# A change to a kernel

A Trainium2 kernel in raw Bass. Each change is traced through the code before it is run; then its result is given, and at the end why.

## The inputs

From the reference program:

~~~python
D_MODEL = 2048
BATCH = 1
SEQ = 256
DEPTH = 2
PLE_DIM = 256
N_BRANCH = 3
BRANCH_W = D_MODEL // 2
W_A = BRANCH_W
S5_GROUP = 16
S5_GROUPS = W_A // S5_GROUP
S5_STATE = 64
S5_DT_MIN = 0.001
S5_DT_MAX = 0.1
W_B = BRANCH_W
HY_ORDER = 2
HY_EMB = 33
HY_FF = 64
HY_DECAY_TARGET = 0.01
HY_FAST_DECAY = 0.3
HY_SLOW_DECAY = 1.5
MLA_HEADS = BRANCH_W // 128
MLA_NOPE = 128
MLA_ROPE = 64
MLA_V = 128
MLA_Q_LORA = D_MODEL // 4
MLA_KV_LORA = D_MODEL // 4
W_C = MLA_HEADS * MLA_V
ROPE_BASE = 10000.0
Q_BLOCK = 128
LN_EPS = 1e-5
RMS_EPS = 1e-6
DEEPNORM_ALPHA = (2 * DEPTH) ** 0.25
DEEPNORM_BETA = (8 * DEPTH) ** -0.25
SPLIT_SIZES = (W_A, W_A, 3 * W_B, W_B, MLA_Q_LORA, MLA_KV_LORA, MLA_ROPE, W_C,
               N_BRANCH * D_MODEL, D_MODEL)
N_IN = sum(SPLIT_SIZES)
kernel_name = "hybrid_s5_hyena_mla_deepnorm_encoder"
~~~

The reference program's inputs, by name, type and shape:

~~~text
x: float32 [1, 256, 2048]
p: float32 [2, 1, 256, 256]
positions: int32 [1, 256]
w_in: float32 [2, 2048, 16448]
s5_lambda_re: float32 [2, 2, 64, 64]
s5_lambda_im: float32 [2, 2, 64, 64]
s5_log_dt: float32 [2, 2, 64]
s5_b_re: float32 [2, 2, 64, 64, 16]
s5_b_im: float32 [2, 2, 64, 64, 16]
s5_c_re: float32 [2, 2, 64, 16, 64]
s5_c_im: float32 [2, 2, 64, 16, 64]
s5_d: float32 [2, 1024]
s5_w_glu: float32 [2, 1024, 1024]
s5_b_glu: float32 [2, 1024]
hy_conv_w: float32 [2, 3, 3072]
hy_conv_b: float32 [2, 3072]
hy_w1: float32 [2, 33, 64]
hy_b1: float32 [2, 64]
hy_w2: float32 [2, 64, 64]
hy_b2: float32 [2, 64]
hy_freq: float32 [2, 2, 64]
hy_w3: float32 [2, 64, 4096]
hy_b3: float32 [2, 4096]
hy_bias: float32 [2, 2, 1024]
mla_q_norm: float32 [2, 512]
mla_w_uq: float32 [2, 512, 1536]
mla_kv_norm: float32 [2, 512]
mla_w_ukv: float32 [2, 512, 2048]
w_lift: float32 [2, 3, 1024, 2048]
w_out: float32 [2, 2048, 2048]
w_ple: float32 [2, 256, 2048]
ln_g: float32 [2, 2048]
ln_b: float32 [2, 2048]
~~~

## The kernel

This version passes the check below. Parts that the changes do not touch are left out, as marked.

~~~python
import math
from contextlib import ExitStack
import numpy as np
import concourse.bass as bass
from concourse import mybir
F32 = mybir.dt.float32
F32R = mybir.dt.float32r
I32 = mybir.dt.int32
ALU = mybir.AluOpType
ACT = mybir.ActivationFunctionType
AX = mybir.AxisListType.X
P = 128
T = 256
D = 2048
DT = D // P
DEPTH = 2
W = 1024
WT = W // P
HEADS = 8
LORA_T = 4
STATE = 64
DIRS = 2
PAIRS = 4
COLS = WT * DIRS * PAIRS
CHUNKS = 4
CW = 512
STEP = 4
HOPS = T // STEP
SEG = HOPS + 2
RING = 4
BLOCKS = 184
BLK = 2048
HALF = BLK // 2
GROUPS = 4
QUARTER = BLK // 4
HALVES = 2 * BLOCKS
ALPHA = (2 * DEPTH) ** 0.25
SCALE = 192 ** -0.5
MAGIC = 12582912.0
TWO_PI = 2 * math.pi
# ... lines 41 to 44 left out
PI_LOW = 3.1415925
LN2_1 = 0.693359375
LN2_2 = math.log(2) - LN2_1
HALF_PI = math.pi / 2
B_AX = 0
B_S5 = B_AX + 8
B_LIFT0 = B_S5 + 64
B_GLU = B_LIFT0 + 1
B_Q = B_GLU + 4
B_K = B_Q + 3
B_V = B_K + 2
B_LIFTA = B_V + 1
B_W3 = B_LIFTA + 24
B_LIFT = B_W3 + 1 - 24
B_PLE = B_LIFT + 72
B_OUT0 = B_PLE + 10
B_WPLE = B_OUT0 + 1
B_OUT = B_WPLE + 1
assert B_OUT + 16 == BLOCKS and all(b % 2 == 0 for b in (B_S5, B_LIFT0, B_LIFT, B_PLE, B_OUT0, B_OUT))
UNSPLIT = (11, 12, 14)
SPLITS = BLOCKS - UNSPLIT[2]
STAGES = ["ax", "s5", "glu", "mla", "lifta", "filt", "hy", "lift", "ple", "out"]
FILLS = {
# ... lines 68 to 78 left out
ZIN = 24 + WT
DVE_STEPS, DVE_S5_STEPS = 458, 23
ACT_STEPS, ACT_S5_STEPS = 8, 1
PER_LAYER = [sum(FILLS[s][b] for s in STAGES) for b in range(8)]
def nth(layer, stage, bank, n):
    before = sum(FILLS[s][bank] for s in STAGES[:STAGES.index(stage)])
    return layer * PER_LAYER[bank] + (before + 1) + n
def read_out(layer, stage, bank, n):
    return nth(layer, stage, bank, n) + 1
def columns(*parts):
    at, out = 0, {}
    for name, n in parts:
        out[name] = (at, at + n)
        at += n
    return out, at
LP, LP_N = columns(("lam_re", COLS), ("lam_im", COLS), ("log_dt", COLS), ("d4", WT * PAIRS), ("b_glu", WT),
# ... lines 95 to 97 left out
CP, CP_N = columns(("cos", 2 * T), ("sin", 2 * T), ("icos", 2 * T), ("isin", 2 * T), ("token4", HOPS),
# ... lines 99 to 101 left out
    def __init__(self, eng, sem, layer, per_layer):
        self.eng, self.sem, self.base, self.n, self.per = eng, sem, layer * per_layer, 0, per_layer
    def did(self, ins):
        ins.then_inc(self.sem, 1)
        self.n += 1
    def wait(self, back=0):
        self.eng.wait_ge(self.sem, self.base + (self.n - back))
    def enter(self, turn, per):
        self.outer = (self.base, self.n, per)
        self.base = self.base + (turn * per + self.n)
        self.n = 0
    def leave(self, turns):
        base, n, per = self.outer
        assert self.n == per, ("steps in a turn", self.n, per)
        self.base, self.n = base, n + turns * per
    def end(self):
        assert self.n == self.per, ("steps in a layer", self.n, self.per)
def trunk(nc, x, blocks, lp, bc, w1, w2, b3, decay, feats, pT, pos, consts, out):
    with ExitStack() as ctx:
        def sb(name, cols, parts=P, dt=F32):
            return ctx.enter_context(nc.sbuf_tensor(name, [parts, cols], dt))
        def sem(name):
            return ctx.enter_context(nc.semaphore(name))
        XH, XL = sb("XH", DT * T, dt=F32R), sb("XL", DT * T, dt=F32R)
        ring = sb("ring", RING * HALF)
        WH, WL = sb("WH", BLK, dt=F32R), sb("WL", BLK, dt=F32R)
        CON = sb("CON", CP_N)
        PAR = sb("PAR", LP_N)
        ROPE = sb("ROPE", 2 * T)
        NS = sb("NS", 16)[:]
        SM = sb("SM", 8)
        arena_at = nc.sbuf_base
        ARENA = nc.alloc_sbuf_tensor_at("ARENA", [P, 130 * T + T // 2], F32, offset=arena_at)
        def area(at, n):
            return ARENA[:, at * T:(at + n) * T]
        def parts(name, at, n):
            return nc.alloc_sbuf_tensor_at(name, [P, n * T], F32R, offset=arena_at + at * T * 4)[:]
        def group(buf, i):
            return buf[:, i * 4 * T:(i + 1) * 4 * T]
        def split(ap, n):
            return ap.rearrange("p (n w) -> p n w", n=n)
        def con(name):
            return CON[:, CP[name][0]:CP[name][1]]
        def par(name, j=0):
            return PAR[:, LP[name][0] + j:LP[name][0] + j + 1]
        slots = [ring[:, s * HALF:(s + 1) * HALF] for s in range(RING)]
        wh = [WH[:, q * QUARTER:(q + 1) * QUARTER] for q in range(4)]
        wl = [WL[:, q * QUARTER:(q + 1) * QUARTER] for q in range(4)]
        xh, xl = split(XH[:], DT), split(XL[:], DT)
        dft_cos, dft_sin = con("cos").rearrange("p (k f) -> p k f", k=2), con("sin").rearrange("p (k f) -> p k f", k=2)
        idft_cos, idft_sin = con("icos").rearrange("p (k f) -> p k f", k=2), con("isin").rearrange("p (k f) -> p k f", k=2)
        ident, ones, half_pi, token4 = con("ident"), con("ones"), con("half_pi"), con("token4")
        PROJ = area(1, 64)
        PROJt = split(PROJ, 64)
        U = area(65, 8)
        Ut = split(U, WT)
        BC_AT = 49 * T
        U4 = area(73, 8)
        T1, T2, V = area(65, 4), area(69, 4), area(81, 4)
        SP = area(85, 5)[:, 0:16 * SEG]
        TH, R4, RR = (area(85, 5)[:, 16 * SEG + i * COLS:16 * SEG + (i + 1) * COLS] for i in range(3))
        E, ET, F, M = area(90, 8), area(98, 4), area(102, 10), area(112, 4)
        CS, RT = area(116, 4), area(120, 2)
        LE, GT = area(122, 2), area(124, 3)[:, 0:COLS * 10]
        BK = ARENA[:, 126 * T + T // 2:130 * T + T // 2]
        Y4 = area(0, 1)
        UP = [(ET if m < 4 else BK)[:, m % 4 * T:(m % 4 + 1) * T] for m in range(WT)]
        SP0 = area(116, 3)
        LRAW, GRAW = area(65, 3)[:, 0:640], area(68, 3)[:, 0:640]
        PA, PB = area(71, 1), area(72, 1)
        YAH, YAL, SIG = parts("YAH", 73, 8), parts("YAL", 81, 8), area(89, 8)
        SQ = area(121, 8)
        RS = area(113, 2)
        PR = area(71, 2)
        ROT = area(65, 4)
        ROOTS = [area(117 + i, 1) for i in range(4)]
        PT = area(89, 4)
        KT, VV = area(93, 4), area(97, 8)
        QN, QR, QT, KN = area(105, 8), area(113, 4), area(117, 4), area(121, 8)
        YC = area(51, 8)
        BC = area(0, 24)
        HH, AB, ED, DEC, B3 = area(35, 8), area(121, 8), area(65, 8), area(25, 4), area(29, 2)
        FRE, FIM = area(89, 16), area(105, 16)
        ZT, YRE, YIM, TM = HH, ED, area(25, 8), AB
        H1, W1, W2, FE, ARG = area(0, 1), area(69, 1)[:, 0:P], area(69, 1)[:, P:2 * P], area(70, 1), [area(41, 1), area(42, 1), area(67, 1)]
        H2 = area(129, 1)
        YCH, YCL, YBH, YBL = parts("YCH", 89, 8), parts("YCL", 97, 8), parts("YBH", 105, 8), parts("YBL", 113, 8)
        MIXA = area(25, 16)
        MIX, PLE = area(73, 16), area(24, 16)
        PLEt = split(PLE, DT)
        GA, LM = split(area(65, 2), 2), split(area(67, 2), 2)
        PTI = area(45, 2)
        MIXH, MIXL = parts("MIXH", 89, 16), parts("MIXL", 105, 16)
        RES = area(0, 16)
        RESt = split(RES, DT)
        SQX = area(41, 16)
        MU, VA, ROOT, VA2 = (area(121 + i, 1) for i in range(4))
        def tiles(buf, at, n, w=T):
            return buf[:, at:at + n * w].rearrange("p (n w) -> p n w", w=w)
        bank = [ctx.enter_context(nc.psum_tensor(f"bank{b}", [P, CW], F32)) for b in range(8)]
        w_loaded = [sem(f"w_loaded{s}") for s in range(RING)]
        w_used = [sem(f"w_used{s}") for s in range(RING)]
        wh_ready = [sem(f"wh_ready{q}") for q in range(4)]
        parts_used = [sem(f"parts_used{q}") for q in range(4)]
        xh_ready, xl_ready = sem("xh_ready"), sem("xl_ready")
# ... lines 207 to 214 left out
        rope_arg, rope_abs, rope_ready = sem("rope_arg"), sem("rope_abs"), sem("rope_ready")
        half_angles, tanh_ready = sem("half_angles"), sem("tanh_ready")
        us_written, us_landed, u4_loaded = sem("us_written"), sem("us_landed"), sem("u4_loaded")
        e_ready, bk_ready, bk_used = sem("e_ready"), sem("bk_ready"), sem("bk_used")
        frac_ready, phase_ready = sem("frac_ready"), sem("phase_ready")
        f_ready, m_ready, s_ready = sem("f_ready"), sem("m_ready"), sem("s_ready")
        ys_written, y4_free, y_loaded = sem("ys_written"), sem("y4_free"), sem("y_loaded")
# ... lines 222 to 232 left out
        u_scratch = nc.dram_tensor("u_scratch", (DEPTH, WT, P, T), F32).ap()
        y_scratch = nc.dram_tensor("y_scratch", (WT, P, T), F32).ap()
        block = ctx.enter_context(nc.Block())
        def load_number(layer, block_, turn=0, per=0):
            return layer * (BLOCKS // 2) + (block_ // 2 + 1) + turn * (per // 2)
        def split_number(layer, block_, turn=0, per=0):
            skipped = 0 if block_ <= B_LIFT0 else UNSPLIT[0] if block_ < B_W3 else UNSPLIT[1] if block_ <= B_OUT0 else UNSPLIT[2]
            return layer * SPLITS + (block_ - skipped + 1) + turn * per
        def lift_a(k):
            return B_LIFTA + k if k else B_LIFT0
        def slot(block_, half):
            return block_ % 2 * 2 + half
        def raw(block_, q):
            s = slot(block_, q // 2)
            return slots[s][:, q % 2 * QUARTER:(q % 2 + 1) * QUARTER]
        def make_wh(act, half, layer, *which):
            act.wait_ge(w_loaded[slot(which[0], half)], load_number(layer, *which) * 16)
            for q in (2 * half, 2 * half + 1):
                act.wait_ge(parts_used[q], split_number(layer, *which))
                nc.scalar.activation(wh[q], raw(which[0], q), ACT.Copy).then_inc(wh_ready[q], 1)
        def make_wl_quarter(q, layer, *which):
            nc.vector.wait_ge(wh_ready[q], split_number(layer, *which))
            nc.vector.tensor_tensor(wl[q], raw(which[0], q), wh[q].bitcast(F32),
                                    ALU.subtract).then_inc(w_used[slot(which[0], q // 2)], 1)
        def make_wl(eng, vec, layer, *which, halves=(0, 1)):
            for half in halves:
                for q in (2 * half, 2 * half + 1):
                    eng.wait_ge(wh_ready[q], split_number(layer, *which))
                    vec.tensor_tensor(wl[q], raw(which[0], q), wh[q].bitcast(F32),
                                      ALU.subtract).then_inc(w_used[slot(which[0], half)], 1)
# ... lines 263 to 320 left out
        def round_phase(dve, st, src, k, r, last=None):
            v = nc.vector
            st.did(v.tensor_scalar(k, src, INV_2PI, MAGIC, ALU.mult, ALU.add)); st.wait()
            st.did(v.tensor_scalar(k, k, -MAGIC, None, ALU.add)); st.wait()
            st.did(v.scalar_tensor_tensor(out=r, in0=k, scalar=-PI_1, in1=src, op0=ALU.mult, op1=ALU.add)); st.wait()
            st.did(v.scalar_tensor_tensor(out=r, in0=k, scalar=-PI_2, in1=r, op0=ALU.mult, op1=ALU.add)); st.wait()
            st.did(v.scalar_tensor_tensor(out=r, in0=k, scalar=-PI_3, in1=r, op0=ALU.mult, op1=ALU.add)); st.wait()
            ins = v.tensor_scalar(r, r, PI_LOW, -PI_LOW, ALU.min, ALU.max)
            if last is not None:
                ins.then_inc(last, 1)
            else:
                st.did(ins); st.wait()
        @block.vector
        def _(dve):
# ... lines 335 to 341 left out
            with dve.Fori(0, DEPTH) as layer:
# ... lines 343 to 346 left out
                def inv_root(x, root, t, n):
                    dve.wait_ge(root_ready, layer * 3 + (n + 1))
                    st.did(v.reciprocal(root, root)); st.wait()
                    st.did(v.tensor_tensor(t, root, root, ALU.mult)); st.wait()
                    st.did(v.tensor_tensor(t, t, x, ALU.mult)); st.wait()
                    st.did(v.tensor_scalar(t, t, -0.5, 1.5, ALU.mult, ALU.add)); st.wait()
                    st.did(v.tensor_tensor(x, root, t, ALU.mult)); st.wait()
                make_wl(dve, v, layer, B_AX)
                for i in range(GROUPS):
                    dve.wait_ge(xh_ready, layer * GROUPS + (i + 1))
                    v.tensor_tensor(group(XL, i), group(RES, i), group(XH, i).bitcast(F32), ALU.subtract).then_inc(xl_ready, 1)
                dve.wait_ge(params_loaded, layer * 32 + 32)
                S = [SP0[:, i * COLS:(i + 1) * COLS] for i in range(12)]
# ... lines 360 to 374 left out
                st.did(v.tensor_scalar(S[4].bitcast(I32), k, 8388608.0, None, ALU.mult)); st.wait()
                st.did(v.tensor_tensor(dt, e, S[4], ALU.mult)); st.wait()
                make_wl(dve, v, layer, B_AX + 1)
                a, th = S[5], S[6]
                st.did(v.tensor_tensor(a, lre, dt, ALU.mult)); st.wait()
                st.did(v.tensor_tensor(S[7], lim, dt, ALU.mult)); st.wait()
                round_phase(dve, st, S[7], S[0], th)
                v.scalar_tensor_tensor(out=S[8], in0=th, scalar=-1.0, in1=th, op0=ALU.mult, op1=ALU.max).then_inc(half_angles, 1)
# ... lines 383 to 386 left out
                t_, s_, c_ = S[9], S[10], S[11]
                st.did(v.tensor_scalar(S[0], t_, -1.0, 1.0, ALU.mult, ALU.add)); st.wait()
                st.did(v.reciprocal(S[1], S[0])); st.wait()
                make_wl(dve, v, layer, B_AX + 2)
                st.did(v.scalar_tensor_tensor(out=S[0], in0=t_, scalar=2.0, in1=S[1], op0=ALU.mult, op1=ALU.mult)); st.wait()
                st.did(v.tensor_scalar(RR, S[0], 1.0, None, ALU.add)); st.wait()
                st.did(v.scalar_tensor_tensor(out=S[2], in0=s_, scalar=2.0, in1=c_, op0=ALU.mult, op1=ALU.mult)); st.wait()
                st.did(v.scalar_tensor_tensor(out=S[4], in0=s_, scalar=-2.0, in1=s_, op0=ALU.mult, op1=ALU.mult)); st.wait()
# ... lines 395 to 400 left out
                st.did(v.tensor_tensor(S[5], lim, lim, ALU.mult)); st.wait()
                st.did(v.tensor_tensor(S[4], S[4], S[5], ALU.add)); st.wait()
                st.did(v.reciprocal(S[4], S[4])); st.wait()
                make_wl(dve, v, layer, B_AX + 3)
                st.did(v.tensor_tensor(S[5], S[0], lre, ALU.mult))
                st.did(v.tensor_tensor(S[6], S[2], lim, ALU.mult)); st.wait()
                st.did(v.tensor_tensor(S[5], S[5], S[6], ALU.add)); st.wait()
                st.did(v.tensor_tensor(S[5], S[5], S[4], ALU.mult))
                st.did(v.tensor_tensor(S[6], S[2], lre, ALU.mult))
                st.did(v.tensor_tensor(S[7], S[0], lim, ALU.mult)); st.wait()
                st.did(v.tensor_tensor(S[6], S[6], S[7], ALU.subtract)); st.wait()
                st.did(v.tensor_tensor(S[6], S[6], S[4], ALU.mult)); st.wait()
                make_wl(dve, v, layer, B_AX + 4)
                lr, li = ([LRAW[:, (r * 5 + k) * COLS:(r * 5 + k + 1) * COLS] for k in range(5)] for r in range(2))
                st.did(v.memset(lr[0], 1.0))
                st.did(v.memset(li[0], 0.0))
                st.did(v.tensor_scalar(lr[1], S[0], 1.0, None, ALU.add))
                st.did(v.tensor_copy(li[1], S[2])); st.wait()
                st.did(v.tensor_tensor(PA[:, 0:COLS], lr[1], lr[1], ALU.mult))
                st.did(v.tensor_tensor(PB[:, 0:COLS], li[1], li[1], ALU.mult))
                st.did(v.scalar_tensor_tensor(out=li[2], in0=lr[1], scalar=2.0, in1=li[1], op0=ALU.mult, op1=ALU.mult)); st.wait()
                st.did(v.tensor_tensor(lr[2], PA[:, 0:COLS], PB[:, 0:COLS], ALU.subtract)); st.wait()
                make_wl(dve, v, layer, B_AX + 5)
                def powers(at, n):
                    return (LRAW[:, (r * 5 + at) * COLS:(r * 5 + at + n) * COLS].rearrange("p (k c) -> p k c", k=n) for r in range(2))
                def product(a, b, o, n, minus, plus):
                    (ar, ai), (br, bi), (o_r, o_i) = a, b, o
                    pa, pb = (x.rearrange("p (k c) -> p k c", k=n) for x in (minus, plus))
                    st.did(v.tensor_tensor(pa, ar, br, ALU.mult))
                    st.did(v.tensor_tensor(pb, ai, bi, ALU.mult)); st.wait()
                    st.did(v.tensor_tensor(o_r, pa, pb, ALU.subtract)); st.wait()
                    st.did(v.tensor_tensor(pa, ar, bi, ALU.mult))
                    st.did(v.tensor_tensor(pb, ai, br, ALU.mult)); st.wait()
                    st.did(v.tensor_tensor(o_i, pa, pb, ALU.add)); st.wait()
                square = [x.unsqueeze(1).to_broadcast([P, 2, COLS]) for x in (lr[2], li[2])]
                product(square, powers(1, 2), powers(3, 2), 2, PA[:, 0:2 * COLS], PB[:, 0:2 * COLS])
                make_wl(dve, v, layer, B_AX + 6)
                factor = [S[i].unsqueeze(1).to_broadcast([P, 5, COLS]) for i in (5, 6)]
                graw = [GRAW[:, r * 5 * COLS:(r + 1) * 5 * COLS].rearrange("p (k c) -> p k c", k=5) for r in range(2)]
                product(factor, powers(0, 5), graw, 5, V[:, 0:5 * COLS], V[:, 2 * T:2 * T + 5 * COLS])
                make_wl(dve, v, layer, B_AX + 7)
                for r in range(2):
                    for d in range(2):
                        for raw_, tab, n in ((LRAW, LE, 4), (GRAW, GT, 5)):
                            src = raw_[:, r * 5 * COLS:(r * 5 + n) * COLS].rearrange("p (k c d q) -> p d c q k", k=n, d=2, q=PAIRS)[:, d]
# ... lines 446 to 456 left out
                v.memset(rts[:, 0:PAIRS, 0:1], 0.0)
                st.did(v.memset(rts[:, PAIRS:8, HOPS - 1:HOPS], 0.0))
                st.wait()
                make_wl(dve, v, layer, B_AX + 8)
                with dve.Fori(0, WT) as ct:
                    st.enter(ct, DVE_S5_STEPS)
                    wl_for = lambda j, q: make_wl_quarter(q, layer, B_S5 + j + 1, ct, 8)
                    def coeff(at, n):
                        return area(49, 16)[:, bass.ds(ct * (2 * T) + at * P, P)].rearrange("p (n h) -> p n h", n=8).unsqueeze(2).to_broadcast([P, 8, n, 16])
                    def power(tab, r, n):
                        return tab[:, bass.ds(ct * (16 * n) + r * (8 * n), 8 * n)].rearrange("p (n k) -> p n k", n=8).unsqueeze(3).to_broadcast([P, 8, n, 16])
                    def terms(buf, n):
                        return buf[:, 0:8 * n * 16].rearrange("p (n k h) -> p n k h", n=8, k=n)
                    br, bi = (coeff(i, 4) for i in range(2))
# ... lines 471 to 496 left out
                    st.wait()
                    st.did(v.tensor_scalar(half(T2, 1), half(T2, 0), MAGIC, -MAGIC, ALU.add, ALU.add))
                    wl_for(1, 1)
                    st.wait()
                    v.tensor_tensor(half(CS, 1), half(T2, 1), half(T2, 0), ALU.subtract).then_inc(frac_ready, 1)
                    st.did(v.tensor_tensor(terms(T1, 5), cr, g_r, ALU.mult))
                    dve.wait_ge(frac_ready, layer * WT + (ct + 1))
# ... lines 504 to 512 left out
                        wl_for(2, g)
                    st.did(v.tensor_tensor(terms(T1, 5), cr, g_i, ALU.mult))
                    wl_for(2, 2)
                    st.did(v.tensor_tensor(terms(T2, 5), ci, g_r, ALU.mult))
                    wl_for(2, 3)
                    st.wait()
                    for g in range(2):
                        v.scalar_tensor_tensor(out=own(F, 1, g), in0=flat(ft[0], g), scalar=-1.0, in1=flat(ft[1], g),
                                               op0=ALU.mult, op1=ALU.subtract).then_inc(f_ready, 1)
                        wl_for(3, g)
                    wl_for(3, 2)
                    wl_for(3, 3)
                    cos_, sin_ = half(CS, 0), half(CS, 1)
                    dve.wait_ge(phase_ready, layer * WT + (ct + 1))
                    dve.wait_ge(f_ready, layer * (2 * WT) + (ct * 2 + 2))
                    full(2, "s5", ct)
                    st.did(v.tensor_tensor(half(T1, 0), cos_, bank[2][:, :], ALU.mult))
                    wl_for(4, 0)
                    free(v.tensor_tensor(half(T1, 1), sin_, bank[2][:, :], ALU.mult), 2)
                    wl_for(4, 1)
                    full(3, "s5", ct)
                    st.did(v.tensor_tensor(half(T2, 0), cos_, bank[3][:, :], ALU.mult))
                    wl_for(4, 2)
                    free(v.tensor_tensor(half(T2, 1), sin_, bank[3][:, :], ALU.mult), 3)
# ... lines 537 to 542 left out
                    out_of(2, "s5", ct)
                    st.did(v.tensor_tensor(half(V, 1), half(T2, 0), half(T1, 1), ALU.subtract))
                    wl_for(5, 1)
                    two = lambda b: b.rearrange("p (r c) -> p r c", r=2)
                    st.wait()
                    for d in range(2):
                        way = slice(None) if d == 0 else slice(None, None, -1)
# ... lines 550 to 556 left out
                    wl_for(6, 0)
                    st.did(v.tensor_tensor(two(T2), sinb, two(T1), ALU.mult))
                    wl_for(6, 1)
                    st.wait()
                    state = lambda r: segs[:, r * 8:(r + 1) * 8, 1:HOPS + 1]
                    by_seg = lambda b: b.rearrange("p (n c) -> p n c", n=8)
                    v.tensor_tensor(state(0), by_seg(half(V, 0)), by_seg(half(T2, 1)), ALU.subtract).then_inc(s_ready, 1)
                    wl_for(6, 2)
                    v.tensor_tensor(state(1), by_seg(half(T2, 0)), by_seg(half(V, 1)), ALU.add).then_inc(s_ready, 1)
                    wl_for(6, 3)
                    dve.wait_ge(s_ready, layer * (2 * WT) + (ct * 2 + 2))
                    wl_for(7, 0)
                    st.did(v.tensor_tensor(split(V[:, 0:T], PAIRS), split(U4[:, bass.ds(ct * T, T)], PAIRS),
                                           PAR[:, bass.ds(ct * PAIRS + LP["d4"][0], PAIRS)].unsqueeze(2).to_broadcast([P, PAIRS, HOPS]), ALU.mult))
                    for q in range(1, 4):
                        wl_for(7, q)
                    dve.wait_ge(y4_free, layer * WT + (ct + 1))
                    st.wait()
                    full(7, "s5", ct)
                    free(v.tensor_tensor(Y4, V[:, 0:T], bank[7][:, 0:T], ALU.add), 7)
                    st.leave(WT)
# ... lines 578 to 596 left out
                def rotate(x1, x2, n, o1, o2, t1, t2):
                    cb, sb_ = (c.unsqueeze(1).to_broadcast([P, n, T]) for c in (cosr, sinr))
                    st.did(v.tensor_tensor(t1, x1, cb, ALU.mult))
                    st.did(v.tensor_tensor(t2, x2, sb_, ALU.mult)); st.wait()
                    st.did(v.tensor_tensor(o1, t1, t2, ALU.subtract)); st.wait()
                    st.did(v.tensor_tensor(t1, x1, sb_, ALU.mult))
                    st.did(v.tensor_tensor(t2, x2, cb, ALU.mult)); st.wait()
                    v.tensor_tensor(o2, t1, t2, ALU.add).then_inc(qk_ready, 1)
# ... lines 605 to 658 left out
                def short_conv(m):
                    u, o = PROJt[:, m, :], bct[:, m, :]
                    if m:
                        dve.wait_ge(z_in, layer * ZIN + m)
                    st.did(v.tensor_scalar(o, u, par("conv_w1", m), par("conv_b", m), ALU.mult, ALU.add)); st.wait()
                    st.did(v.scalar_tensor_tensor(out=o[:, 1:T], in0=u[:, 0:T - 1], scalar=par("conv_w0", m), in1=o[:, 1:T],
                                                  op0=ALU.mult, op1=ALU.add)); st.wait()
                    v.scalar_tensor_tensor(out=o[:, 0:T - 1], in0=u[:, 1:T], scalar=par("conv_w2", m), in1=o[:, 0:T - 1],
                                           op0=ALU.mult, op1=ALU.add).then_inc(z_in, 1)
# ... lines 668 to 771 left out
                def add_ple(m):
                    out_of(2 + m % 2, "ple", m // 2)
                    return v.tensor_tensor(RESt[:, m, :], RESt[:, m, :], PLEt[:, m, :], ALU.add)
# ... lines 775 to 786 left out
                def add_out(turn, j):
                    full(j % 2, "out", turn * 2 + j // 2)
                    xs = RES[:, bass.ds(turn * (4 * T) + j * T, T)]
                    free(v.tensor_tensor(xs, xs, bank[j % 2][:, 0:T], ALU.add), j % 2)
# ... lines 791 to 822 left out
        def _(act):
# ... lines 824 to 830 left out
            with act.Fori(0, DEPTH) as layer:
# ... lines 832 to 838 left out
                for i in range(GROUPS):
                    act.wait_ge(x_ready, layer * GROUPS + (i + 1))
                    a.activation(group(XH, i), group(RES, i), ACT.Copy).then_inc(xh_ready, 1)
                S = [SP0[:, i * COLS:(i + 1) * COLS] for i in range(12)]
                for half in range(2):
# ... lines 844 to 848 left out
                for m in range(WT):
                    if m:
                        for half in range(2):
                            make_wh(act, half, layer, B_AX + m + 1)
                    full(m % 2, "ax", m // 2)
                    by_step = UP[m].rearrange("p (t c) -> p t c", t=STEP)
                    free(a.activation(by_step, bank[m % 2][:, 0:T].rearrange("p (c t) -> p t c", t=STEP), ACT.Copy), m % 2)
                with act.Fori(0, WT) as ct:
                    st.enter(ct, ACT_S5_STEPS)
                    def evict(j):
                        full(j % 2, "s5", ct * 4 + j // 2)
                        free(a.activation(PROJ[:, bass.ds(ct * (8 * T) + j * T, T)], bank[j % 2][:, 0:T], ACT.Copy), j % 2)
                    def turned(q):
                        b = 4 + q % 2
                        full(b, "s5", ct * 3 + q // 2)
                        free(a.activation(ET[:, q % 2 * CW:(q % 2 + 1) * CW], bank[b][:, :], ACT.Copy), b)
                    def copies(q):
                        for d in range(2):
                            first = (STEP - 1) * (1 - d) * 32
                            src = E.rearrange("p (r n c) -> p r n c", r=2, c=P)[:, :, d * PAIRS + q, first:first + 32].unsqueeze(2).to_broadcast([P, 2, STEP, 32])
                            dst = BK[:, (q % 2) * CW + d * 2 * P:(q % 2) * CW + (d + 1) * 2 * P].rearrange("p (r t c) -> p r t c", r=2, t=STEP)
                            a.activation(dst, src, ACT.Copy).then_inc(bk_ready, 1)
                    def window(d, t):
                        rows = slice(32 * t, 32 * t + 32)
                        lags = slice(0, STEP - t) if d == 0 else slice(STEP - 1 - t, STEP)
                        outs = slice(t, STEP) if d == 0 else slice(0, t + 1)
                        src = bank[4 + d][rows, :].rearrange("p (q k c) -> p q k c", q=PAIRS, k=STEP)
                        dst = M[rows, d * CW:(d + 1) * CW].rearrange("p (q k c) -> p q k c", q=PAIRS, k=STEP)
                        return a.activation(dst[:, :, outs, :], src[:, :, lags, :], ACT.Copy)
                    def split_high(j):
                        for half in range(2):
                            make_wh(act, half, layer, B_S5 + j + 1, ct, 8)
# ... lines 881 to 897 left out
                    a.activation(rts[:, 0:PAIRS, 1:HOPS], rate(0), ACT.Copy)
                    a.activation(rts[:, PAIRS:8, 0:HOPS - 1], rate(PAIRS), ACT.Copy).then_inc(phase_ready, 1)
                    evict(2)
                    turned(2)
# ... lines 902 to 1026 left out
        def _(pe):
# ... lines 1028 to 1033 left out
            with pe.Fori(0, DEPTH) as layer:
                def take_bank(b, stage, n):
                    pe.wait_ge(psum_free[b], nth(layer, stage, b, n))
                def out_of(b, stage, n):
                    pe.wait_ge(psum_free[b], read_out(layer, stage, b, n))
                def done(ins, b):
                    ins.then_inc(psum_full[b], 1)
                pending = []
                def release(ins):
                    if pending:
                        ins.then_inc(*pending.pop(0))
                def settle():
                    while pending:
                        pe.drain().then_inc(*pending.pop(0))
                def unsplit(block_):
                    for half in range(2):
                        pe.wait_ge(w_loaded[slot(block_, half)], load_number(layer, block_) * 16)
                    return ring[:, block_ % 2 * BLK:(block_ % 2 + 1) * BLK]
                def used(block_):
                    for half in range(2):
                        pending.append((w_used[slot(block_, half)], 2))
                def column(w, o, rhs, k, w0=0):
                    for i in range(k):
                        ins = mm(o, w[:, (w0 + i) * P:(w0 + i + 1) * P], rhs(i), start=i == 0, stop=i == k - 1)
                        if i < k - 1:
                            release(ins)
                    return ins
                def half_block(o, half, hi, lo, start, stop, *which):
                    for i in range(8):
                        q = half * 2 + i // 4
                        if i % 4 == 0:
                            pe.wait_ge(w_used[slot(which[0], half)], load_number(layer, *which) * 2 + (i // 4 - 1))
                            if which[0] == B_AX:
                                pe.wait_ge(xl_ready, layer * GROUPS + (q + 1))
                        h, l = (b[q][:, i % 4 * P:(i % 4 + 1) * P] for b in (wh, wl))
                        for n, (w_, x_) in enumerate(((h, hi[:, i, :]), (h, lo[:, i, :]), (l, hi[:, i, :]))):
                            ins = mm(o, w_, x_, start=start and i == 0 and n == 0, stop=stop and i == 7 and n == 2)
                            if i == 3 and n == 2:
                                ins.then_inc(parts_used[q], 1)
                            elif i < 7 or n < 2:
                                release(ins)
                    pending.append((parts_used[q], 1))
                    return ins
                def whole_block(b, hi, lo, *which):
                    o = bank[b][:, 0:T]
                    half_block(o, 0, hi[:, 0:8, :], lo[:, 0:8, :], True, False, *which)
                    done(half_block(o, 1, hi[:, 8:16, :], lo[:, 8:16, :], False, True, *which), b)
                for m in range(WT):
                    take_bank(m % 2, "ax", m // 2)
                    whole_block(m % 2, xh, xl, B_AX + m)
                settle()
                with pe.Fori(0, WT) as ct:
                    part_of = lambda buf, r, d, q, w: buf[:, (r * 8 + d * PAIRS + q) * w:(r * 8 + d * PAIRS + q + 1) * w]
                    u4 = lambda q: U4[:, bass.ds(ct * T + q * HOPS, HOPS)]
                    def block_at(j):
                        take_bank(j % 2, "s5", ct * 4 + j // 2)
                        whole_block(j % 2, xh, xl, B_S5 + j, ct, 8)
                    def turn(q):
                        b = 4 + q % 2
                        if q == 0:
                            pe.wait_ge(e_ready, layer * (4 * WT) + (ct * 4 + 4))
                        take_bank(b, "s5", ct * 3 + q // 2)
                        for i in range(4):
                            ins = nc.tensor.transpose(bank[b][:, i * P:(i + 1) * P], part_of(E, i % 2, i // 2, q, P), ident)
                            if i < 3:
                                release(ins)
                        done(ins, b)
# ... lines 1101 to 1256 left out
                def filter_taps(c):
                    pe.wait_ge(b3_loaded, layer * (48 * CHUNKS) + (c + 1) * 48)
                    for q in (0, 2, 1, 3):
                        d, t = q // 2, q % 2
                        rows = slice(64 * d, 64 * d + 64)
                        take_bank(2 + q, "filt", c)
                        mm(bank[2 + q][:, :], H2[rows, t * P:(t + 1) * P], w[rows, c * CW:(c + 1) * CW], start=True, stop=False)
                        done(mm(bank[2 + q][:, :], ones[rows, :], B3[rows, :], start=False, stop=True), 2 + q)
                    if c == CHUNKS - 1:
                        used(B_W3)
# ... lines 1267 to 1366 left out
def block_of(tiles_):
    return np.concatenate(tiles_, axis=1)
def column_tiles(w, cols):
    return [w[k:k + P, cols] for k in range(0, w.shape[0], P)]
def weight_blocks(w_in, w_glu, w_uq, w_ukv, w3, w_lift, w_ple, w_out):
# ... lines 1372 to 1378 left out
    out += [block_of(column_tiles(w_in, np.tile(np.arange(32), 4) + c_kr + 32 * i)) for i in range(2)]
# ... lines 1380 to 1384 left out
    for half in range(2):
# ... lines 1386 to 1389 left out
    for half in range(2):
# ... lines 1391 to 1408 left out
def feature_tiles(a):
    return np.ascontiguousarray(np.moveaxis(a.reshape(-1, P), 1, 0))
def shape_constants():
    con = np.zeros((P, CP_N), np.float32)
    def put(name, a):
        con[:, CP[name][0]:CP[name][1]] = a
# ... lines 1415 to 1424 left out
    half = 32
    inv = np.float32(10000.0) ** (-np.arange(half, dtype=np.float32) / np.float32(half))
    put("inv_freq", np.tile(inv, 4)[:, None])
# ... lines 1428 to 1437 left out
def kernel(x, p, positions, w_in, s5_lambda_re, s5_lambda_im, s5_log_dt, s5_b_re, s5_b_im, s5_c_re, s5_c_im,
# ... lines 1439 to 1442 left out
    def tile_rows(a):
        return np.ascontiguousarray(np.moveaxis(a.reshape(T, -1, P), (2, 1), (0, 1)).reshape(P, -1))
    def states(a):
        return a.reshape(DIRS, WT, PAIRS, 2, STATE).transpose(3, 4, 1, 0, 2).reshape(P, COLS)
    def pair_rows(a):
        return np.tile(a.reshape(WT * PAIRS, 2 * 16).T, (STEP, 1))
# ... lines 1449 to 1457 left out
    for l in range(DEPTH):
        blocks.append(weight_blocks(i["w_in"][l], i["w_glu"][l], i["w_uq"][l], i["w_ukv"][l], i["w3"][l],
                                    i["w_lift"][l], i["w_ple"][l], i["w_out"][l]))
        twice = lambda a: np.tile(a, 2)[:, None]
# ... lines 1462 to 1484 left out
    args = {k: nc.dram_tensor(f"in_{k}", v.shape, mybir.dt.from_np(v.dtype), kind="ExternalInput").ap()
            for k, v in given.items()}
    args["out"] = nc.dram_tensor("out_x", (P, DT * T), F32, kind="ExternalOutput").ap()
# ... lines 1488 to 1492 left out
~~~

## The check

Each version is built for the chip and then run in the instruction-level simulator with its race detector on. The run must end, and the outputs must be finite and agree with the reference within bounds. A version can fail by a data race, a semaphore race, a deadlock, NaN or inf, wrong values, a read of memory that it has not written, or a refusal by the build. The simulator fills memory that was never written with NaN and refuses most reads of bytes that still belong to an earlier tile. The race detector takes semaphore waits and drains, with what follows from them, as order. Queue order serves between TensorE's matmuls and transposes, except in the row-tile case below; on another engine it does not order a compute instruction's write after an earlier compute instruction's read, whatever the distance. It also counts as data races, when nothing orders them, two engines on one PSUM bank and 32-partition quadrant, reads included; two matmuls from different row tiles of one tiling mode into one bank and quadrant; and two Pool instructions in which different Q7 cores both read or both write the same 16 partitions, the cores being counted from each operand's start partition. A wait on an engine's compute instruction covers its earlier compute instructions. Most reads of SBUF or PSUM bytes last written under another tensor's name are refused, padding included.

## Change 1, to the kernel above

~~~diff
--- before.py
+++ after.py
@@ -122,7 +122,8 @@
             return ctx.enter_context(nc.sbuf_tensor(name, [parts, cols], dt))
         def sem(name):
             return ctx.enter_context(nc.semaphore(name))
-        XH, XL = sb("XH", DT * T, dt=F32R), sb("XL", DT * T, dt=F32R)
+        XX = sb("XX", 2 * DT * T, dt=F32R)
+        XH, XL = XX[:, 0:DT * T], XX[:, DT * T:2 * DT * T]
         ring = sb("ring", RING * HALF)
         WH, WL = sb("WH", BLK, dt=F32R), sb("WL", BLK, dt=F32R)
         CON = sb("CON", CP_N)
@@ -147,7 +148,8 @@
         slots = [ring[:, s * HALF:(s + 1) * HALF] for s in range(RING)]
         wh = [WH[:, q * QUARTER:(q + 1) * QUARTER] for q in range(4)]
         wl = [WL[:, q * QUARTER:(q + 1) * QUARTER] for q in range(4)]
-        xh, xl = split(XH[:], DT), split(XL[:], DT)
+        xh, xl = split(XH, DT), split(XL, DT)
+        xx = XX[:].rearrange("p (r k t) -> p r k t", r=2, k=DT)
         dft_cos, dft_sin = con("cos").rearrange("p (k f) -> p k f", k=2), con("sin").rearrange("p (k f) -> p k f", k=2)
         idft_cos, idft_sin = con("icos").rearrange("p (k f) -> p k f", k=2), con("isin").rearrange("p (k f) -> p k f", k=2)
         ident, ones, half_pi, token4 = con("ident"), con("ones"), con("half_pi"), con("token4")
@@ -215,6 +217,7 @@
         rope_arg, rope_abs, rope_ready = sem("rope_arg"), sem("rope_abs"), sem("rope_ready")
         half_angles, tanh_ready = sem("half_angles"), sem("tanh_ready")
         us_written, us_landed, u4_loaded = sem("us_written"), sem("us_landed"), sem("u4_loaded")
+        moved = sem("moved")
         e_ready, bk_ready, bk_used = sem("e_ready"), sem("bk_ready"), sem("bk_used")
         frac_ready, phase_ready = sem("frac_ready"), sem("phase_ready")
         f_ready, m_ready, s_ready = sem("f_ready"), sem("m_ready"), sem("s_ready")
@@ -351,6 +354,10 @@
                     st.did(v.tensor_tensor(t, t, x, ALU.mult)); st.wait()
                     st.did(v.tensor_scalar(t, t, -0.5, 1.5, ALU.mult, ALU.add)); st.wait()
                     st.did(v.tensor_tensor(x, root, t, ALU.mult)); st.wait()
+                def add_input(m):
+                    dve.wait_ge(moved, layer * (9 * WT) + (m + 1))
+                    by_step = UP[m].rearrange("p (t c) -> p t c", t=STEP)
+                    free(v.tensor_tensor(by_step, by_step, bank[m % 2][:, 0:T].rearrange("p (c t) -> p t c", t=STEP), ALU.add), m % 2)
                 make_wl(dve, v, layer, B_AX)
                 for i in range(GROUPS):
                     dve.wait_ge(xh_ready, layer * GROUPS + (i + 1))
@@ -388,6 +395,7 @@
                 st.did(v.tensor_scalar(S[0], t_, -1.0, 1.0, ALU.mult, ALU.add)); st.wait()
                 st.did(v.reciprocal(S[1], S[0])); st.wait()
                 make_wl(dve, v, layer, B_AX + 2)
+                add_input(0)
                 st.did(v.scalar_tensor_tensor(out=S[0], in0=t_, scalar=2.0, in1=S[1], op0=ALU.mult, op1=ALU.mult)); st.wait()
                 st.did(v.tensor_scalar(RR, S[0], 1.0, None, ALU.add)); st.wait()
                 st.did(v.scalar_tensor_tensor(out=S[2], in0=s_, scalar=2.0, in1=c_, op0=ALU.mult, op1=ALU.mult)); st.wait()
@@ -402,6 +410,7 @@
                 st.did(v.tensor_tensor(S[4], S[4], S[5], ALU.add)); st.wait()
                 st.did(v.reciprocal(S[4], S[4])); st.wait()
                 make_wl(dve, v, layer, B_AX + 3)
+                add_input(1)
                 st.did(v.tensor_tensor(S[5], S[0], lre, ALU.mult))
                 st.did(v.tensor_tensor(S[6], S[2], lim, ALU.mult)); st.wait()
                 st.did(v.tensor_tensor(S[5], S[5], S[6], ALU.add)); st.wait()
@@ -411,6 +420,7 @@
                 st.did(v.tensor_tensor(S[6], S[6], S[7], ALU.subtract)); st.wait()
                 st.did(v.tensor_tensor(S[6], S[6], S[4], ALU.mult)); st.wait()
                 make_wl(dve, v, layer, B_AX + 4)
+                add_input(2)
                 lr, li = ([LRAW[:, (r * 5 + k) * COLS:(r * 5 + k + 1) * COLS] for k in range(5)] for r in range(2))
                 st.did(v.memset(lr[0], 1.0))
                 st.did(v.memset(li[0], 0.0))
@@ -421,6 +431,7 @@
                 st.did(v.scalar_tensor_tensor(out=li[2], in0=lr[1], scalar=2.0, in1=li[1], op0=ALU.mult, op1=ALU.mult)); st.wait()
                 st.did(v.tensor_tensor(lr[2], PA[:, 0:COLS], PB[:, 0:COLS], ALU.subtract)); st.wait()
                 make_wl(dve, v, layer, B_AX + 5)
+                add_input(3)
                 def powers(at, n):
                     return (LRAW[:, (r * 5 + at) * COLS:(r * 5 + at + n) * COLS].rearrange("p (k c) -> p k c", k=n) for r in range(2))
                 def product(a, b, o, n, minus, plus):
@@ -435,10 +446,12 @@
                 square = [x.unsqueeze(1).to_broadcast([P, 2, COLS]) for x in (lr[2], li[2])]
                 product(square, powers(1, 2), powers(3, 2), 2, PA[:, 0:2 * COLS], PB[:, 0:2 * COLS])
                 make_wl(dve, v, layer, B_AX + 6)
+                add_input(4)
                 factor = [S[i].unsqueeze(1).to_broadcast([P, 5, COLS]) for i in (5, 6)]
                 graw = [GRAW[:, r * 5 * COLS:(r + 1) * 5 * COLS].rearrange("p (k c) -> p k c", k=5) for r in range(2)]
                 product(factor, powers(0, 5), graw, 5, V[:, 0:5 * COLS], V[:, 2 * T:2 * T + 5 * COLS])
                 make_wl(dve, v, layer, B_AX + 7)
+                add_input(5)
                 for r in range(2):
                     for d in range(2):
                         for raw_, tab, n in ((LRAW, LE, 4), (GRAW, GT, 5)):
@@ -458,8 +471,14 @@
                 st.did(v.memset(rts[:, PAIRS:8, HOPS - 1:HOPS], 0.0))
                 st.wait()
                 make_wl(dve, v, layer, B_AX + 8)
+                add_input(6)
+                add_input(7)
                 with dve.Fori(0, WT) as ct:
                     st.enter(ct, DVE_S5_STEPS)
+                    def add_block(j):
+                        tile_ = PROJ[:, bass.ds(ct * (8 * T) + j * T, T)]
+                        dve.wait_ge(moved, layer * (9 * WT) + (ct * WT + (j + WT + 1)))
+                        free(v.tensor_tensor(tile_, tile_, bank[j % 2][:, 0:T], ALU.add), j % 2)
                     wl_for = lambda j, q: make_wl_quarter(q, layer, B_S5 + j + 1, ct, 8)
                     def coeff(at, n):
                         return area(49, 16)[:, bass.ds(ct * (2 * T) + at * P, P)].rearrange("p (n h) -> p n h", n=8).unsqueeze(2).to_broadcast([P, 8, n, 16])
@@ -497,6 +516,7 @@
                     st.wait()
                     st.did(v.tensor_scalar(half(T2, 1), half(T2, 0), MAGIC, -MAGIC, ALU.add, ALU.add))
                     wl_for(1, 1)
+                    add_block(0)
                     st.wait()
                     v.tensor_tensor(half(CS, 1), half(T2, 1), half(T2, 0), ALU.subtract).then_inc(frac_ready, 1)
                     st.did(v.tensor_tensor(terms(T1, 5), cr, g_r, ALU.mult))
@@ -513,6 +533,7 @@
                         wl_for(2, g)
                     st.did(v.tensor_tensor(terms(T1, 5), cr, g_i, ALU.mult))
                     wl_for(2, 2)
+                    add_block(1)
                     st.did(v.tensor_tensor(terms(T2, 5), ci, g_r, ALU.mult))
                     wl_for(2, 3)
                     st.wait()
@@ -521,6 +542,7 @@
                                                op0=ALU.mult, op1=ALU.subtract).then_inc(f_ready, 1)
                         wl_for(3, g)
                     wl_for(3, 2)
+                    add_block(2)
                     wl_for(3, 3)
                     cos_, sin_ = half(CS, 0), half(CS, 1)
                     dve.wait_ge(phase_ready, layer * WT + (ct + 1))
@@ -530,6 +552,7 @@
                     wl_for(4, 0)
                     free(v.tensor_tensor(half(T1, 1), sin_, bank[2][:, :], ALU.mult), 2)
                     wl_for(4, 1)
+                    add_block(3)
                     full(3, "s5", ct)
                     st.did(v.tensor_tensor(half(T2, 0), cos_, bank[3][:, :], ALU.mult))
                     wl_for(4, 2)
@@ -543,6 +566,7 @@
                     out_of(2, "s5", ct)
                     st.did(v.tensor_tensor(half(V, 1), half(T2, 0), half(T1, 1), ALU.subtract))
                     wl_for(5, 1)
+                    add_block(4)
                     two = lambda b: b.rearrange("p (r c) -> p r c", r=2)
                     st.wait()
                     for d in range(2):
@@ -557,6 +581,7 @@
                     wl_for(6, 0)
                     st.did(v.tensor_tensor(two(T2), sinb, two(T1), ALU.mult))
                     wl_for(6, 1)
+                    add_block(5)
                     st.wait()
                     state = lambda r: segs[:, r * 8:(r + 1) * 8, 1:HOPS + 1]
                     by_seg = lambda b: b.rearrange("p (n c) -> p n c", n=8)
@@ -566,11 +591,13 @@
                     wl_for(6, 3)
                     dve.wait_ge(s_ready, layer * (2 * WT) + (ct * 2 + 2))
                     wl_for(7, 0)
+                    add_block(6)
                     st.did(v.tensor_tensor(split(V[:, 0:T], PAIRS), split(U4[:, bass.ds(ct * T, T)], PAIRS),
                                            PAR[:, bass.ds(ct * PAIRS + LP["d4"][0], PAIRS)].unsqueeze(2).to_broadcast([P, PAIRS, HOPS]), ALU.mult))
                     for q in range(1, 4):
                         wl_for(7, q)
                     dve.wait_ge(y4_free, layer * WT + (ct + 1))
+                    add_block(7)
                     st.wait()
                     full(7, "s5", ct)
                     free(v.tensor_tensor(Y4, V[:, 0:T], bank[7][:, 0:T], ALU.add), 7)
@@ -852,12 +879,12 @@
                             make_wh(act, half, layer, B_AX + m + 1)
                     full(m % 2, "ax", m // 2)
                     by_step = UP[m].rearrange("p (t c) -> p t c", t=STEP)
-                    free(a.activation(by_step, bank[m % 2][:, 0:T].rearrange("p (c t) -> p t c", t=STEP), ACT.Copy), m % 2)
+                    a.activation(by_step, bank[m % 2][:, T:2 * T].rearrange("p (c t) -> p t c", t=STEP), ACT.Copy).then_inc(moved, 1)
                 with act.Fori(0, WT) as ct:
                     st.enter(ct, ACT_S5_STEPS)
                     def evict(j):
                         full(j % 2, "s5", ct * 4 + j // 2)
-                        free(a.activation(PROJ[:, bass.ds(ct * (8 * T) + j * T, T)], bank[j % 2][:, 0:T], ACT.Copy), j % 2)
+                        a.activation(PROJ[:, bass.ds(ct * (8 * T) + j * T, T)], bank[j % 2][:, T:2 * T], ACT.Copy).then_inc(moved, 1)
                     def turned(q):
                         b = 4 + q % 2
                         full(b, "s5", ct * 3 + q // 2)
@@ -1078,16 +1105,37 @@
                     o = bank[b][:, 0:T]
                     half_block(o, 0, hi[:, 0:8, :], lo[:, 0:8, :], True, False, *which)
                     done(half_block(o, 1, hi[:, 8:16, :], lo[:, 8:16, :], False, True, *which), b)
+                def wide_half(b, half, *which):
+                    for i in range(8):
+                        q = half * 2 + i // 4
+                        if i % 4 == 0:
+                            pe.wait_ge(w_used[slot(which[0], half)], load_number(layer, *which) * 2 + (i // 4 - 1))
+                            if which[0] == B_AX:
+                                pe.wait_ge(xl_ready, layer * GROUPS + (q + 1))
+                        h, l = (buf[q][:, i % 4 * P:(i % 4 + 1) * P] for buf in (wh, wl))
+                        k = half * 8 + i
+                        ins = mm(bank[b][:, :], h, xx[:, :, k, :], start=(k == 0), stop=(k == DT - 1), skip_group_check=True)
+                        release(ins)
+                        ins = mm(bank[b][:, 0:T], l, xh[:, k, :], start=False, stop=(k == DT - 1), skip_group_check=True)
+                        if i == 3:
+                            ins.then_inc(parts_used[q], 1)
+                        elif i < 7:
+                            release(ins)
+                    pending.append((parts_used[q], 1))
+                    return ins
+                def wide_block(b, *which):
+                    wide_half(b, 0, *which)
+                    done(wide_half(b, 1, *which), b)
                 for m in range(WT):
                     take_bank(m % 2, "ax", m // 2)
-                    whole_block(m % 2, xh, xl, B_AX + m)
+                    wide_block(m % 2, B_AX + m)
                 settle()
                 with pe.Fori(0, WT) as ct:
                     part_of = lambda buf, r, d, q, w: buf[:, (r * 8 + d * PAIRS + q) * w:(r * 8 + d * PAIRS + q + 1) * w]
                     u4 = lambda q: U4[:, bass.ds(ct * T + q * HOPS, HOPS)]
                     def block_at(j):
                         take_bank(j % 2, "s5", ct * 4 + j // 2)
-                        whole_block(j % 2, xh, xl, B_S5 + j, ct, 8)
+                        wide_block(j % 2, B_S5 + j, ct, 8)
                     def turn(q):
                         b = 4 + q % 2
                         if q == 0:
~~~

### Trace

1. Hunks, in order.
 - `XH`, `XL` become halves of one tensor `XX` (2·16·256 float32r columns, the same total bytes).
 - `xh`, `xl` are split from those views; `xx` is a four-dimensional view `p r k t`.
 - New semaphore `moved`.
 - DVE gets `add_input(m)`: it waits `moved`, adds bank m%2 columns 0:256 to `UP[m]`, and frees the bank.
 - Calls: `add_input(0)` to `add_input(5)` each follow `make_wl` of `B_AX + 2` to `B_AX + 7`; 6 and 7 follow `make_wl` of `B_AX + 8`.
 - DVE gets `add_block(j)` inside the S5 loop, on `PROJ` and banks 0/1, called eight times a turn.
 - ACT's `UP` copy and `evict` now read columns 256:512 and increment `moved` in place of `psum_free`.
 - PE gets `wide_half` and `wide_block`, which replace `whole_block` in the ax loop and in `block_at`.

2. Operands and sums. The wide matmul streams `xx[:, :, k, :]`, 2·256 = 512 columns, into a whole 2 KiB bank, the limit the Trainium skill gives for one matmul. At k=0 it has `start`, so the 512 columns are overwritten; the narrow matmul then adds `l` times `xh` into 0:256 without `start`, where the wide matmul has just set the bits. Columns 0:256 hold h·xh + l·xh, columns 256:512 hold h·xl; their sum is the old three-product sum. The values hold. Whether `mm` passes `skip_group_check` through lies in lines left out.

3. First reads of `XX`. ACT writes `group(XH, i)` and DVE writes `group(XL, i)`, now under the name `XX`; PE waits `xl_ready` at each quarter of `B_AX`, and each `xl_ready` follows the matching `xh_ready`. The first quarter of block 0 waits q+1 = 1, covering k 0 to 3 of both parts. This closes.

4. `moved` counts. In layer 0 the eight ax copies bring it to 8, and 64 evictions bring it to 72 = 9·WT. `add_input(0)` waits 1, `add_input(7)` waits 8; `add_block(0)` at ct=0 waits 9, and j=7 at ct=7 waits 56+16 = 72. Layer 1 starts at 72. Only ACT increments it. The counts agree, given evictions in order of j (some of those calls are left out).

5. Bank conflict. Can ACT and DVE meet on one bank? DVE reads only after `moved`, which is attached to ACT's read of that bank, and PE returns only after DVE's `free`. ACT's read follows `full`. The chain ACT, DVE, PE orders every access to a fill.

6. Liveness of the ax loop. The release of a bank has moved from ACT to DVE, so it now sits behind whatever DVE waits on earlier. First, the starting counts. `nth(0,"ax",0,0)` = 1 for the first fill of bank 0, so `psum_free[0]` needs a starting 1, from a left-out line. Fill 1 of bank 0 (block m=2) needs 2, which takes the free of block 0. Likewise `split_number(0, 0)` = 1, so each `parts_used[q]` has a starting 1, and block 2 needs 3: blocks 0 and 1 both finished with quarter q. A larger starting value would let ACT overwrite `wh[q]` under the preceding block in the passing kernel.

7. When is `parts_used[3]` incremented for a block? In `wide_half` with half=1, i=3 gives q=2, and `ins.then_inc(parts_used[q], 1)` fires for quarter 2 directly. Quarter 3 only gets `pending.append((parts_used[q], 1))` after the loop. `pending` is emptied by `release(ins)` on a later matmul or by `settle()`. `done` increments only `psum_full`. `settle()` stands after the whole `for m in range(WT)` loop. So quarter 3 of block m is released by the first matmul of block m+1.

8. Blocks 0 and 1. PE takes bank 0 (count 1), runs block 0, takes bank 1 (count 1). The first matmul of block 1 releases `parts_used[3]` to 2; its later matmuls bring quarters 0, 1 and 2 to 3. Block 1 ends with quarter 3 pending. PE next meets `take_bank(0, "ax", 1)`: `psum_free[0]` must reach 2, and the matmul that would release quarter 3 comes after that wait.

9. ACT at that moment. For m=0: `full(0)`, copy from bank 0, `moved` = 1, no free. For m=1: `make_wh` of `B_AX + 2`, half 0 then half 1. Quarters 0, 1 and 2 find `parts_used` at 3. Quarter 3 waits `parts_used[3]` ≥ 3 and finds 2. ACT stops there.

10. DVE at that moment. `make_wl(dve, v, layer, B_AX + 2)` uses both halves by default. Quarters 0 to 2 proceed. Quarter 3 waits `wh_ready[3]` ≥ 3 and has 2, since ACT has not written it. `add_input(0)`, whose `free` would raise `psum_free[0]` to 2, stands after this `make_wl`.

11. Does another increment open the ring? The free of fill 0 of bank 0 comes only from `add_input(0)`; ACT's old `free` is gone. In the old code ACT's copy for m=0 freed bank 0 before `make_wh` of block 2, so PE could begin block 2 and release quarter 3 with its first matmul; that path was cut. Block 2's own `w_used` wait for quarter 0 is satisfiable, but PE stands before it. The cycle is closed: PE waits for DVE's free, DVE for ACT's `wh[3]`, ACT for PE's `parts_used[3]`.

12. S5 calls, briefly. `add_block(0)` follows only `wl_for(1, 1)`, quarter 1 of the block that wants bank 0, before its quarter 3; `add_block(1)` follows `wl_for(2, 2)`, whose quarter 2 is incremented directly. These placements avoid the same ring. `add_block(7)` follows `wl_for(7, 3)`, where PE's next block needs bank 0, freed by `add_block(6)`. `add_input(6)` follows `make_wl` of block 8, whose quarter 3 can be released by `settle()`. The ring belongs to the calls for m=0 to 5.

13. Weighing. Values, counts and bank order hold in the printed lines. The wait cycle at ax block 2 of layer 0 rests on printed lines and on starting counts fixed by the first waits; no schedule avoids it, and it precedes any output. A refusal of the strided moving operand or the new keyword is a lesser possibility. The forecast is a deadlock.

Verdict before the run: it deadlocks (chance of passing: 4 in 100).

### Result

The version deadlocked.

~~~text
DeadlockException: Deadlock detected!
simulate(): machine quiescent with 8 timeline(s) still parked — deadlock:
  Core 0: ACT waits for PE, PE waits for ACT.
  The program has branches, so an instruction said to be still to come may never run.
  Core 0: ACT is stuck at I-4104 (Activation, kernel.py:255): parts_used3 (Sem115) is 2 and must be >= 3. PE I-6237 (Matmult, kernel.py:1117) adds 1 on each pass of its loop, and PE is stuck in that loop at I-12262; 77 more instructions would add to it.
  Core 0: PE is stuck at I-12262 (FusedRegOps, just before kernel.py:1117): psum_free0 (Sem128) is 1 and must be >= 2. ACT I-4571 (Activation, kernel.py:967) would add 1, but comes 188 instructions after I-4104, where ACT is stuck; 63 more instructions would add to it.
  Core 0: DVE is stuck at I-739 (TensorTensor, kernel.py:264): wh_ready3 (Sem111) is 2 and must be >= 3. ACT I-4045 (Activation, kernel.py:255) adds 1 on each pass of its loop, and ACT is stuck in that loop at I-4104; 81 more instructions would add to it.
  Core 0: PL is stuck at I-11967 (FusedRegOps, just before kernel.py:294): psum_free0 (Sem128) is 1 and must be >= 2. ACT I-4571 (Activation, kernel.py:967) would add 1, but comes 188 instructions after I-4104, where ACT is stuck; 63 more instructions would add to it.
  Core 0: SP is stuck at I-11960 (FusedRegOps, just before kernel.py:275): w_used1 (Sem105) is 3 and must be >= 4. PE I-7152 (Matmult, kernel.py
~~~

## Trying a fix

Steps 8 to 11 found this ring: ACT lacks `parts_used3` 3 (has 2), PE lacks `psum_free0` 2 (has 1), and DVE lacks `wh_ready3` 3 (has 2). `add_input(m)` must precede quarter 3 of `B_AX + m + 2`, so all six calls move. The message is cut in SP's line.

~~~diff
--- before.py
+++ after.py
@@ -395,6 +395,6 @@
                 st.did(v.tensor_scalar(S[0], t_, -1.0, 1.0, ALU.mult, ALU.add)); st.wait()
                 st.did(v.reciprocal(S[1], S[0])); st.wait()
+                add_input(0)
                 make_wl(dve, v, layer, B_AX + 2)
-                add_input(0)
                 st.did(v.scalar_tensor_tensor(out=S[0], in0=t_, scalar=2.0, in1=S[1], op0=ALU.mult, op1=ALU.mult)); st.wait()
                 st.did(v.tensor_scalar(RR, S[0], 1.0, None, ALU.add)); st.wait()
@@ -410,6 +410,6 @@
                 st.did(v.tensor_tensor(S[4], S[4], S[5], ALU.add)); st.wait()
                 st.did(v.reciprocal(S[4], S[4])); st.wait()
+                add_input(1)
                 make_wl(dve, v, layer, B_AX + 3)
-                add_input(1)
                 st.did(v.tensor_tensor(S[5], S[0], lre, ALU.mult))
                 st.did(v.tensor_tensor(S[6], S[2], lim, ALU.mult)); st.wait()
@@ -420,6 +420,6 @@
                 st.did(v.tensor_tensor(S[6], S[6], S[7], ALU.subtract)); st.wait()
                 st.did(v.tensor_tensor(S[6], S[6], S[4], ALU.mult)); st.wait()
+                add_input(2)
                 make_wl(dve, v, layer, B_AX + 4)
-                add_input(2)
                 lr, li = ([LRAW[:, (r * 5 + k) * COLS:(r * 5 + k + 1) * COLS] for k in range(5)] for r in range(2))
                 st.did(v.memset(lr[0], 1.0))
@@ -431,6 +431,6 @@
                 st.did(v.scalar_tensor_tensor(out=li[2], in0=lr[1], scalar=2.0, in1=li[1], op0=ALU.mult, op1=ALU.mult)); st.wait()
                 st.did(v.tensor_tensor(lr[2], PA[:, 0:COLS], PB[:, 0:COLS], ALU.subtract)); st.wait()
+                add_input(3)
                 make_wl(dve, v, layer, B_AX + 5)
-                add_input(3)
                 def powers(at, n):
                     return (LRAW[:, (r * 5 + at) * COLS:(r * 5 + at + n) * COLS].rearrange("p (k c) -> p k c", k=n) for r in range(2))
@@ -446,11 +446,11 @@
                 square = [x.unsqueeze(1).to_broadcast([P, 2, COLS]) for x in (lr[2], li[2])]
                 product(square, powers(1, 2), powers(3, 2), 2, PA[:, 0:2 * COLS], PB[:, 0:2 * COLS])
+                add_input(4)
                 make_wl(dve, v, layer, B_AX + 6)
-                add_input(4)
                 factor = [S[i].unsqueeze(1).to_broadcast([P, 5, COLS]) for i in (5, 6)]
                 graw = [GRAW[:, r * 5 * COLS:(r + 1) * 5 * COLS].rearrange("p (k c) -> p k c", k=5) for r in range(2)]
                 product(factor, powers(0, 5), graw, 5, V[:, 0:5 * COLS], V[:, 2 * T:2 * T + 5 * COLS])
+                add_input(5)
                 make_wl(dve, v, layer, B_AX + 7)
-                add_input(5)
                 for r in range(2):
                     for d in range(2):
~~~

`add_input(m)` needs ACT's copy m, which needs `wh` of block m+1 and the first matmul of that block; DVE has already made its `wl` and freed block m-1. The bank is then free before quarter 3 of block m+2 is asked for. `settle()` covers block 8, so calls 6 and 7 stay. No count changes. The risk is a second fault in the S5 loop, where the left-out evictions may sit behind a DVE result, or a race on `PROJ`. Chance of passing: 77 in 100.

The patched version passed the check.

The pass shows that, in the simulator, the ring is gone and the S5 loop, whose evictions the forecast could only guess at, hides no second fault; the patched version was not run on a chip. It cures the fault and keeps the wide matmuls. Only quarter 3 required the move. The wait for ACT's copy m adds no order to the `wl` quarters of block m+2: they already waited for `wh_ready`, and ACT makes `wh` of block m+2 only after copy m. What is new is that DVE's add of block m now comes before quarters 0 to 2 as well. No hunk was tested alone.

## Why change 1 failed

The rule is that a bank's release must not stand behind a wait that, directly or through other engines, only work after PE's next wait for that bank can satisfy. Here that work is the next block's first matmul: `wide_half`, like `half_block` before it, leaves quarter 3's increment in `pending` for it, `settle()` standing after the ax loop. Before the change, ACT freed the bank ahead of `make_wh` for the block that reuses it; the change put the free on DVE, behind `make_wl` of that block. A chip would likely hang too (not run): the Trainium skill lists unsatisfiable semaphore waits as a cause of hangs.

The trace in hindsight. The forecast was right, and steps 7 to 11 decided it. The starting counts in step 6 were inferred from waits, as their lines are left out; the message's values agree. Step 4 leaned on eviction calls partly left out, and step 2 on `mm`; the patched version keeps both, so its run settles them for the simulator. Step 12's view that the ring is limited to m = 0 to 5 agrees with a pass that leaves `add_input(6)`, `add_input(7)` and the `add_block` calls in place.

To carry over. When a bank's release moves to another engine, list every wait that engine meets before the release, and check whether any of them needs, directly or through another engine, an increment that PE makes only after its wait for that bank.
